# A change to a kernel

A Trainium2 kernel in raw Bass. Each change is traced through the code before it is run; then its result is given, and at the end why.

## The inputs

From the reference program:

~~~python
D_MODEL = 1024
BATCH = 1
SEQ = 256
DEPTH = 2
HGRN_HEADS = 4
HGRN_DIM = 128
HGRN_WIDTH = HGRN_HEADS * HGRN_DIM
RET_HEADS = 4
RET_DIM = 128
RET_WIDTH = RET_HEADS * RET_DIM
SWA_Q_HEADS = 8
SWA_KV_HEADS = 2
SWA_DIM = 64
SWA_Q_WIDTH = SWA_Q_HEADS * SWA_DIM
SWA_KV_WIDTH = SWA_KV_HEADS * SWA_DIM
WINDOW = 128
SWA_BLOCK = 128
N_BRANCHES = 3
CHUNK = 64
ROPE_THETA = 10000.0
N_MEM = 256
X_HEADS = 4
X_DIM = D_MODEL // X_HEADS
PEER_HEADS = 8
PEER_N_KEYS = 128
PEER_N_EXPERTS = PEER_N_KEYS * PEER_N_KEYS
PEER_TOPK = 16
PEER_QDIM = 256
PEER_HALF = PEER_QDIM // 2
PEER_TOK_BLOCK = 128
EPS = 1e-6
NEG_BIG = -1e30
TINY = 1e-30
IN_SIZES = (HGRN_WIDTH,) * 4 + (RET_WIDTH,) * 4 + (SWA_Q_WIDTH, SWA_KV_WIDTH, SWA_KV_WIDTH, N_BRANCHES * D_MODEL)
IN_COLS = int(sum(IN_SIZES))
IN_SPLITS = tuple(int(c) for c in np.cumsum(IN_SIZES)[:-1])
kernel_name = 'hybrid_hgrn2_retnet_swa_peer'
_drawn_inputs = setup_inputs
def setup_inputs(seed: int = 0) -> dict:
    key = jax.random.key(seed)
    ks = jax.random.split(key, 24)
    f32 = jnp.float32
    nrm = lambda k, shape, scale: jax.random.normal(k, shape, f32) * scale
    gain = lambda k, shape: 1.0 + 0.02 * jax.random.normal(k, shape, f32)
    offset = jax.random.randint(ks[2], (BATCH, 1), 0, 4096, dtype=jnp.int32)
    positions = offset + jnp.arange(SEQ, dtype=jnp.int32)[None, :]
    return {
        'x': nrm(ks[0], (BATCH, SEQ, D_MODEL), 1.0),
        'mem': nrm(ks[1], (BATCH, N_MEM, D_MODEL), 1.0),
        'positions': positions,
        'ln_mix': gain(ks[3], (DEPTH, D_MODEL)),
        'w_in': nrm(ks[4], (DEPTH, D_MODEL, IN_COLS), D_MODEL ** -0.5),
        'lb_param': nrm(ks[5], (DEPTH, HGRN_WIDTH), 1.0),
        'hgrn_norm': gain(ks[6], (DEPTH, HGRN_WIDTH)),
        'swa_sinks': nrm(ks[7], (DEPTH, SWA_Q_HEADS), 0.5),
        'w_br_hgrn': nrm(ks[8], (DEPTH, HGRN_WIDTH, D_MODEL), HGRN_WIDTH ** -0.5),
        'w_br_ret': nrm(ks[9], (DEPTH, RET_WIDTH, D_MODEL), RET_WIDTH ** -0.5),
        'w_br_swa': nrm(ks[10], (DEPTH, SWA_Q_WIDTH, D_MODEL), SWA_Q_WIDTH ** -0.5),
        'w_out': nrm(ks[11], (DEPTH, D_MODEL, D_MODEL), D_MODEL ** -0.5),
        'ln_xq': gain(ks[12], (DEPTH, D_MODEL)),
        'ln_xkv': gain(ks[13], (DEPTH, D_MODEL)),
        'w_xq': nrm(ks[14], (DEPTH, D_MODEL, D_MODEL), D_MODEL ** -0.5),
        'w_xk': nrm(ks[15], (DEPTH, D_MODEL, D_MODEL), D_MODEL ** -0.5),
        'w_xv': nrm(ks[16], (DEPTH, D_MODEL, D_MODEL), D_MODEL ** -0.5),
        'w_xo': nrm(ks[17], (DEPTH, D_MODEL, D_MODEL), D_MODEL ** -0.5),
        'ln_ffn': gain(ks[18], (DEPTH, D_MODEL)),
        'peer_wq': nrm(ks[19], (DEPTH, D_MODEL, PEER_HEADS * PEER_QDIM), D_MODEL ** -0.5),
        'peer_keys': nrm(ks[20], (DEPTH, 2, PEER_HEADS, PEER_N_KEYS, PEER_HALF), PEER_HALF ** -0.5),
        'peer_u': nrm(ks[21], (DEPTH, PEER_N_EXPERTS, D_MODEL), D_MODEL ** -0.5),
        'peer_v': nrm(ks[22], (DEPTH, PEER_N_EXPERTS, D_MODEL), PEER_HEADS ** -0.5),
        'ln_final': gain(ks[23], (D_MODEL,)),
    }
def setup_inputs(seed=0):
    import zlib
    import numpy as np
    out = dict(_drawn_inputs(seed))
    spreads = {}
    factors = {'swa_sinks': 4.165, 'ln_xq': 3.651, 'ln_xkv': 3.042, 'ln_final': 2.904}
    for name, (base, spread) in spreads.items():
        noise = np.random.default_rng([zlib.crc32(name.encode()), seed]).standard_normal(out[name].shape)
        drawn = base * np.exp(spread * noise) if base else spread * noise
        out[name] = jnp.asarray(drawn.astype(out[name].dtype))
    for name, factor in factors.items():
        out[name] = (out[name] * factor).astype(out[name].dtype)
    return out
~~~

## The kernel

This version passes the check below. Parts that the changes do not touch are left out, as marked.

~~~python
from contextlib import ExitStack
import numpy as np
import concourse.bass as bass
from concourse import mybir
ALU = mybir.AluOpType
ACT = mybir.ActivationFunctionType
AX = mybir.AxisListType
F32 = mybir.dt.float32
F32R = mybir.dt.float32r
BF16 = mybir.dt.bfloat16
I32 = mybir.dt.int32
U32 = mybir.dt.uint32
P = 128
# ... lines 14 to 16 left out
NT = T // P
DEPTH = 2
EPS = 1e-6
TINY = 1e-30
NEG_BIG = -1e30
HEADS = 4
SWA_DIM = 64
N_MEM = 256
XH = 4
PH = 8
# ... lines 27 to 33 stand in the diff
BATCHES = T // BATCH
# ... lines 35 to 41 stand in the diff
G_BR0, G_LATE, G_BR1, G_BR2 = 15, 16, 17, 18
G_BR = (G_BR0, G_BR1, G_BR2)
G_OUT, G_XK, G_XQ, G_XV, G_XO = 19, 21, 23, 25, 27
G_WQ = 29
G_AHEAD = 33
G_MAIN = G_AHEAD + AHEAD // SLOTS
N_MAIN = (NK - AHEAD) // 2
G_TAIL = G_MAIN + N_MAIN
N_TAIL = AHEAD // SLOTS
GROUPS = G_TAIL + N_TAIL
# ... lines 52 to 60 left out
def lay_constants():
# ... lines 62 to 67 left out
    def rotation(dim):
        r = np.zeros((P, P), f)
# ... lines 70 to 77 left out
    decay = np.zeros((P, HEADS, 3 * P))
# ... lines 79 to 83 left out
    level = np.zeros((P, 7, P), np.int32)
    for i, m in enumerate(LEVELS[1:8]):
        level[:, i] = (s // (2 * m) == t // (2 * m)) & ((s // m) % 2 == 0) & ((t // m) % 2 == 1)
    window = np.zeros((P, 3 * P), f)
# ... lines 88 to 94 left out
def build(nc, a):
    ctx = ExitStack()
    with ctx:
        def sb(name, shape, dt=F32):
            return ctx.enter_context(nc.sbuf_tensor(name, shape, dt))
        sems = {}
        def sem(name):
            if name not in sems:
                sems[name] = ctx.enter_context(nc.semaphore(name))
            return sems[name]
        x = sb("x", [P, KC, T])
        ring = sb("ring", [P, SLOTS, D])
# ... lines 107 to 113 stand in the diff
        iota_f = sb("iota_f", [P, P])
        ones = sb("ones", [P, P])
        zeros = sb("zeros", [P, P], BF16)
        smalls = sb("smalls", [P, DEPTH, 44])
        small = sb("small", [P, 44])
        gains = {"mix": 0, "xq": 8, "xkv": 16, "ffn": 24}
        hgain = small[:, 32:36]
        sink = small[:, 36:44]
        lower_all = sb("lower_all", [P, DEPTH, HEADS])
        low = sb("low", [P, HEADS])
        oml = sb("oml", [P, HEADS])
        gfin = sb("gfin", [P, KC])
        eps = sb("eps", [P, 1])
        rinv = sb("rinv", [P, T])
        minv = sb("minv", [P, N_MEM])
        negm = sb("negm", [P, 8])
        mx = sb("mx", [P, 8])
        rsum = sb("rsum", [P, 8])
        esink = sb("esink", [P, 8])
        arena = sb("arena", [P, 27392])
        def part(at, *shape, dt=F32, of=arena):
            n = int(np.prod(shape)) // (2 if dt is BF16 else 1)
            v = of[:, at:at + n]
            if of is arena and dt is not F32:
                v = v.bitcast(dt)
            if len(shape) == 1:
                return v
            names = "abcd"[:len(shape)]
            return v.rearrange(f"p ({' '.join(names)}) -> p {' '.join(names)}",
                               **{k: n for k, n in zip(names, shape)})
# ... lines 144 to 147 left out
        rv = part(4608, NT, 512)
# ... lines 149 to 152 left out
        hi = part(9728, NT, 512)
# ... lines 154 to 156 left out
        wv = part(14336, NT, P)
# ... lines 158 to 189 left out
        xv = part(18688, NT, D)
        keys = part(20736, 2 * PH, NK)
        actv = part(0, AHEAD, T)
        kscore = part(10240, 2, NT, SLOTS, NK)
        pq = part(14336, 2 * SLOTS, T)
        cand = part(16640, PH, TOPK * TOPK)
        candw = part(18688, PH, TOPK * TOPK)
        hot = part(20736, P, TOPK, dt=BF16)
        cidx = part(21760, PH, TOPK, dt=U32)
        cij = part(21888, 2, P, dt=U32)
        cijb = part(22144, 2, P, dt=BF16)
        cbest = part(22272, NT, PH, TOPK)
        gsum = part(22528, NT, PH)
        work = part(22784, NT, SLOTS, NK)
# ... lines 204 to 215 stand in the diff
        branch_r = [part(0, 3, HEADS, T, of=o_r), part(3072, 3, HEADS, T, of=o_r)]
        mn_r = [part(0, KC, N_MEM, of=o_r), part(2048, KC, N_MEM, of=o_r)]
        xo_r = mn_r
        hr = [h_r[:, 0], h_r[:, 1]]
        gated_r = [part(0, 2, T, of=o_r), part(512, 2, T, of=o_r)]
        bank = ctx.enter_context(nc.psum_tensor("banks", [P, 8, 512], F32))
        four = bank[:, 0:4, :]
        def pview(b, banks, pattern, **k):
            return bank[:, b:b + banks, :].rearrange("p b n -> p (b n)").rearrange(pattern, **k)
        def tile_out(n):
# ... lines 226 to 232 stand in the diff
            return ap.unsqueeze(axis).to_broadcast(s)
        def loaded(eng, g, s):
            eng.wait_ge(sem(f"slot{s}_loaded"), (g + 1) * 16)
        def used(eng, g, s):
            eng.wait_ge(sem(f"slot{s}_used"), g + 2)
        block = ctx.enter_context(nc.Block())
        @block.sync
        def _(sp):
            for dst, src in ((x[:, :, :], a["x"]), (mem, a["mem"]), (smalls[:, :, :], a["small"]),
                             (lbp, a["lb"]), (gfin[:, :], a["gfin"]), (freq[:, :], a["c_freq"]), (ident[:, :], a["c_ident"]), (iota_f[:, :], a["c_iota"])):
                sp.dma_start(dst, src).then_inc(sem("consts"), 16)
            def load(g, s):
                sp.dma_start(ring[:, s, :], a["stream"][bass.ds(g * SLOTS + s, 1)].rearrange("a p n -> (a p) n")
                             ).then_inc(sem(f"slot{s}_loaded"), 16)
# ... lines 247 to 251 left out
            with sp.Fori(0, DEPTH) as l:
                def gate_tile(j, parity):
                    sp.wait_ge(sem("multiplied"), l * NK + j * GB - GB)
                    sp.dma_start(gate_tiles[:, parity], a["gates"][:, :, bass.ds(j * GB, GB), :].rearrange("c p b t -> p c b t")
                                 ).then_inc(sem(f"gate{parity}_loaded"), 16)
                def refills(g, slots=range(SLOTS)):
                    for s in slots:
                        refill(l * GROUPS + g, s)
                with sp.Fori(1, G_MAIN + 1) as g:
                    refills(g)
                for parity in range(2):
                    sp.wait_ge(sem(f"gates_kept{parity}"), l * 128 + 144)
                sp.dma_start(gate_tiles[:, 0], a["gates"][:, :, 0:GB, :].rearrange("c p b t -> p c b t")
                             ).then_inc(sem("gate0_loaded"), 16)
                refills(G_MAIN + 1)
                sp.dma_start(gate_tiles[:, 1], a["gates"][:, :, GB:2 * GB, :].rearrange("c p b t -> p c b t")
                             ).then_inc(sem("gate1_loaded"), 16)
                with sp.Fori(0, N_MAIN // 8 - 1) as i:
                    for r in range(2):
                        for k in range(4):
                            refills(G_MAIN + 2 + 4 * r + k + i * 8)
# ... lines 273 to 275 left out
                gate_tile(N_MAIN // 4, 0)
                for k in range(2, -1, -1):
                    refills(G_TAIL - k)
                with sp.Fori(0, N_TAIL // 4 - 1) as i:
                    for r in range(2):
                        refills(G_TAIL + 1 + r * 2 + i * 4, (0, 1))
                        gate_tile(N_MAIN // 4 + 1 + r + i * 2, 1 - r)
                        refills(G_TAIL + 1 + r * 2 + i * 4, (2, 3))
                        refills(G_TAIL + 2 + r * 2 + i * 4)
                refills(GROUPS - 3, (0, 1))
                gate_tile(NK // GB - 1, 1)
                refills(GROUPS - 3, (2, 3))
                refills(GROUPS - 2)
                refills(GROUPS - 1)
                refills(GROUPS)
# ... lines 291 to 294 left out
        @block.gpsimd
        def _(pool):
            def low_part(g, s):
                pool.wait_ge(sem(f"high{s}"), g + 1)
                pool.tensor_tensor(w_lo[:, s, :], ring[:, s, :], w_hi[:, s, :], ALU.subtract
                                   ).then_inc(sem(f"low{s}"), 1)
# ... lines 301 to 311 stand in the diff
        def _(pe):
            pe.wait_ge(sem("consts"), N_CONST)
            pe.wait_ge(sem("setup_dve"), 2)
            pe.sem_inc(sem("spread"), 2)
            for s in range(SLOTS):
                pe.sem_inc(sem(f"slot{s}_used"), 1)
            def rms_sums(src, chunks, ready, at, out):
                pe.wait_ge(ready, at)
# ... lines 320 to 323 left out
            def rms_pairs(at):
                for k in range(KC):
                    if k % 2 == 0:
                        pe.wait_ge(sem("squared"), at + k // 2 + 1)
                    m = pe.matmul(bank[:, 6, 0:T], ones[:, :], square[:, k, :], start=(k == 0), stop=(k == KC - 1))
                m.then_inc(sem("summed"), 1)
            with pe.Fori(0, DEPTH) as l:
                def ev(name, n=1, per=1):
                    pe.wait_ge(sem(name), l * per + n)
                def settle():
                    pe.sem_inc(sem("pe_settled"), 1)
                def wait_tile(g, s):
                    pe.wait_ge(sem(f"low{s}"), l * GROUPS + g + 1)
# ... lines 337 to 356 left out
                def token_pair(g, s, n, src):
                    wait_tile(g, s)
                    wait_tile(g, s + 1)
                    for t in range(NT):
# ... lines 361 to 372 left out
                def groups(g0, count, n0, tile, src):
                    settle()
                    with pe.Fori(0, count) as i:
                        group(g0 + i, n0 + i * SLOTS, tile, src)
                rms_pairs(l * SQUARES)
                with pe.Fori(0, 2) as i:
# ... lines 379 to 429 left out
                def window_turn(half):
                    ev("win_probs", half + 1, 2)
                    for j in range(4):
                        for n in range(3):
                            m = pe.transpose(bank[:, j, n * P:(n + 1) * P], wp[:, j, n * P:(n + 1) * P], ident[:, :])
# ... lines 435 to 461 left out
                def level(i, left=left, right=right):
                    ev("level_ready", i + 1, 9)
                    for j in range(HEADS * NT):
# ... lines 465 to 503 left out
                settle()
                with pe.Fori(0, 2) as i:
# ... lines 506 to 515 left out
                for hd in range(XH):
                    all_free(T_XQ + 2 * hd + 2)
                    for t in range(NT):
# ... lines 519 to 522 left out
                settle()
                with pe.Fori(0, 2) as i:
# ... lines 525 to 527 left out
                for hd in range(XH):
                    for t in range(NT):
                        for c in range(2):
                            m = pe.transpose(xt[:, hd, c, t * P:(t + 1) * P],
                                             xp[:, hd * 2 + t, c * P:(c + 1) * P], ident[:, :])
# ... lines 533 to 542 left out
                def square_sum(k):
                    pe.wait_ge(sem("squared"), l * SQUARES + 5 + k + 1)
                    return pe.matmul(bank[:, 6, 0:T], ones[:, :],
                                     square[:, k, :] if isinstance(k, int) else
                                     square[:, bass.ds(k, 1), :].rearrange("p a t -> p (a t)"),
                                     start=False, stop=True, skip_group_check=True)
                pe.matmul(bank[:, 6, 0:T], zeros[:, :], bc(zeros[:, :], 1, 2), start=True, stop=True)
                with pe.Fori(0, 2) as i:
# ... lines 551 to 556 left out
                def key_scores(i, r):
                    pe.wait_ge(sem("bank_free"), l * TILES + T_WQ + (i * 2 + r + 1) * SLOTS + 2)
                    pe.wait_ge(sem("keys_out"), l * 4 + i * 2 + r + 1)
                    for t in range(NT):
                        for k in range(SLOTS):
                            m = pe.matmul(bank[:, 2 * r + t, k * P:(k + 1) * P],
                                          pq[:, r * SLOTS + k, t * P:(t + 1) * P],
                                          keys[:, bass.ds((i * 2 + r) * SLOTS + k, 1), :].rearrange("p a n -> p (a n)"),
# ... lines 565 to 567 left out
                settle()
                with pe.Fori(0, 2) as i:
# ... lines 570 to 576 left out
                def up(g, s, b, parity):
                    wait_tile(g, s)
                    pe.wait_ge(sem("up_free"), l * NK + b + 1)
                    for k in range(KC):
                        m = product3(tile_out(parity), weights(s, k), [v[:, k, :] for v in hr], k == 0, k == KC - 1)
                    m.then_inc(sem(f"slot{s}_used"), 1)
                def up_group(i):
                    for s in range(SLOTS):
                        up(G_AHEAD + i, s, i * SLOTS + s, s)
# ... lines 586 to 599 stand in the diff
                    for t in range(BATCH):
# ... lines 601 to 616 stand in the diff
                    for t in range(NT):
                        for u, v in ((0, 0), (1, 0), (0, 1)):
                            for half in range(2):
                                m = pe.matmul(bank[:, 2 * t + half, :], gated_r[v][:, parity, t * P:(t + 1) * P],
                                              (w_hi, w_lo)[u][:, s, half * 512:(half + 1) * 512],
                                              start=False, stop=True, skip_group_check=True)
                    m.then_inc(sem(f"slot{s}_used"), 1)
                settle()
                with pe.Fori(0, N_MAIN) as i:
                    for r in range(2):
                        up(G_MAIN + i, 2 * r, AHEAD + i * 2 + r, r)
                        down(G_MAIN + i, 2 * r + 1, i * 2 + r, r)
                settle()
                with pe.Fori(0, N_TAIL) as i:
                    for s in range(SLOTS):
                        down(G_TAIL + i, s, NK - AHEAD + i * SLOTS + s, s % 2)
                pe.wait_ge(sem("up_free"), l * NK + NK + 2)
                for t in range(NT):
                    ev(f"y_out{t}")
                    for k in range(KC):
                        m = pe.transpose(bank[:, 4 + k // 2, (k % 2) * T + t * P:(k % 2) * T + (t + 1) * P],
                                         y_rows[:, t, k * P:(k + 1) * P], ident[:, :])
# ... lines 639 to 642 left out
        def _(act):
# ... lines 644 to 661 left out
            for parity in range(2):
                act.sem_inc(sem(f"gates_kept{parity}"), 16)
# ... lines 664 to 671 left out
            with act.Fori(0, DEPTH) as l:
                def ev(name, n=1, per=1):
                    act.wait_ge(sem(name), l * per + n)
                def copied(n):
                    act.wait_ge(sem("bank_free"), l * TILES + n + 2)
                def split_next(g, s):
                    used(act, l * GROUPS + g, s)
                    high_part(l * GROUPS + g + 1, s)
                def parts(src, dst, made, at, per, done):
                    ev(made, at, per)
# ... lines 682 to 692 left out
                def evac(g, s, dst):
                    used(act, l * GROUPS + g, s)
                    act.activation(dst, tile_out(s).rearrange("p (a t) -> p a t", a=dst.shape[1]), ACT.Copy
                                   ).then_inc(sem("bank_free"), 1)
                    high_part(l * GROUPS + g + 1, s)
# ... lines 698 to 700 left out
                def evac_groups(g0, count, out):
                    with act.Fori(0, count) as i:
# ... lines 703 to 706 left out
                def by_feature(dst):
                    return lambda n: dst[:, bass.ds(n, 1), :]
                def evac_pair(g, s, pair, dst, cols=2 * P):
                    ev("token_half", pair + 1, PAIRS)
                    act.activation(dst(0), tile_out(0)[:, 0:cols], ACT.Copy).then_inc(sem("bank_free"), 1)
                    used(act, l * GROUPS + g, s)
                    act.activation(dst(1), tile_out(1)[:, 0:cols], ACT.Copy).then_inc(sem("bank_free"), 1)
                    act.sem_inc(sem(f"slot{s + 1}_used"), 1)
                    high_part(l * GROUPS + g + 1, s)
                    high_part(l * GROUPS + g + 1, s + 1)
                def evac_tokens(g, pair, dst, n0=0):
                    for s in (0, 2):
                        evac_pair(g, s, pair + s // 2,
                                  lambda t: dst[:, t, bass.ds((n0 + s) * P, 2 * P)])
# ... lines 721 to 844 left out
                act.dma_start(keys, a["keys"][bass.ds(l, 1)].rearrange("a p g n -> (a p) g n")
# ... lines 846 to 853 left out
                with act.Fori(0, 2) as i:
# ... lines 855 to 869 left out
                with act.Fori(0, 2) as i:
# ... lines 871 to 881 left out
                def gelu(g, s, parity, slot):
                    used(act, l * GROUPS + g, s)
                    act.activation(actv[:, slot, :] if isinstance(slot, int) else
                                   actv[:, bass.ds(slot, 1), :].rearrange("p a t -> p (a t)"),
                                   tile_out(parity), ACT.Gelu).then_inc(sem("up_free"), 1)
                    high_part(l * GROUPS + g + 1, s)
                def gelu_group(i):
                    for s in range(SLOTS):
                        gelu(G_AHEAD + i, s, s, i * SLOTS + s)
                with act.Fori(0, 10) as i:
                    gelu_group(i)
                ev("keys_read", 6, 4)
                with act.Fori(10, PURE) as i:
                    gelu_group(i)
# ... lines 896 to 904 stand in the diff
                    act.activation(chunk[:, :, at:at + BATCH],
                                   bank[:, 6 + parity, :].rearrange("p (t b) -> p b t", t=BATCH), ACT.Copy
                                   ).then_inc(sem("spread_free"), 1)
                per_chunk = CHUNK // BATCH
                with act.Fori(0, MIXED) as i:
                    for q in range(WOVEN):
                        for j in batches_of(q):
                            kept = sem(f"gates_kept{j // per_chunk % 2}")
                            chunk = stage[:, j // per_chunk % 2]
                            if j % per_chunk == 0:
                                act.wait_ge(kept, l * 128 + i * 64 + j // per_chunk // 2 * 16 + 16)
                            spread_out(i * (BATCHES // MIXED) + j, j % 2, chunk, j % per_chunk * BATCH)
                            if j % per_chunk == per_chunk - 1:
# ... lines 918 to 926 stand in the diff
                                   ).then_inc(sem("gated_high"), 1)
                gated_high(0, 0)
                with act.Fori(0, N_MAIN) as i:
                    for r in range(2):
                        gated_high(i * 2 + r + 1, 1 - r)
                        gelu(G_MAIN + i, 2 * r, r, TURN + i * 2 + r)
                        split_next(G_MAIN + i, 2 * r + 1)
                def tail(i, last):
                    for s in range(SLOTS):
                        if not (last and s == SLOTS - 1):
                            gated_high(NK - AHEAD + i * SLOTS + s + 1, (s + 1) % 2)
                        split_next(G_TAIL + i, s)
                with act.Fori(0, N_TAIL - 1) as i:
# ... lines 940 to 946 left out
        def _(dve):
            chained = [0]
            def link(ins):
                chained[0] += 1
                ins.then_inc(sem("setup_chain"), 1)
                dve.wait_ge(sem("setup_chain"), chained[0])
            dve.sem_inc(sem("x_ready"), 1)
            dve.memset(eps[:, :], EPS)
            dve.memset(zeros[:, :], 0.0)
            dve.memset(ones[:, :], 1.0).then_inc(sem("setup_dve"), 1)
            dve.wait_ge(sem("consts"), N_CONST)
            dve.tensor_copy(iota[:, :], iota_f[:, :]).then_inc(sem("setup_dve"), 1)
# ... lines 959 to 967 left out
            for d in range(1, DEPTH):
                link(dve.tensor_tensor(top, top, lbp[:, d, :], ALU.add))
            link(dve.reciprocal(top, top))
            for d in range(DEPTH):
                link(dve.tensor_tensor(lbp[:, d, :], lbp[:, d, :], top, ALU.mult))
            link(dve.tensor_copy(lower_all[:, 0, :], lbp[:, 0, :]))
            for d in range(1, DEPTH):
                link(dve.tensor_tensor(lower_all[:, d, :], lower_all[:, d - 1, :], lbp[:, d, :], ALU.add))
# ... lines 976 to 978 left out
            link(dve.reciprocal(minv[:, :], minv[:, :]))
            def scaled(n, gain, done, then=None):
                dve.wait_ge(sem("rooted"), n + 1)
                dve.reciprocal(rinv[:, :], rinv[:, :]).then_inc(sem("inverted"), 1)
                dve.wait_ge(sem("inverted"), n + 1)
                for k in range(KC):
                    dve.scalar_tensor_tensor(h[:, k, :], x[:, k, :], gain[:, k:k + 1], rinv[:, :],
                                             ALU.mult, ALU.mult).then_inc(sem(done), 1)
# ... lines 987 to 990 left out
            with dve.Fori(0, DEPTH) as l:
                chained = [0]
                def link(ins):
                    chained[0] += 1
                    ins.then_inc(sem("chain"), 1)
                    dve.wait_ge(sem("chain"), l * CHAIN + chained[0])
                def ev(name, n=1, per=1):
                    dve.wait_ge(sem(name), l * per + n)
                def settle():
                    dve.sem_inc(sem("settled"), 1)
                def out_of_banks(n):
                    dve.wait_ge(sem("bank_free"), l * TILES + n + 2)
                def low_of(dst, src, hi, high, at, per, done):
                    ev(high, at, per)
# ... lines 1005 to 1009 left out
                link(dve.tensor_copy(small[:, :], smalls[:, bass.ds(l, 1), :].rearrange("p a n -> p (a n)")))
                link(dve.tensor_copy(low[:, :], lower_all[:, bass.ds(l, 1), :].rearrange("p a n -> p (a n)")))
                link(dve.tensor_scalar(oml[:, :], low[:, :], -1.0, 1.0, ALU.mult, ALU.add))
# ... lines 1013 to 1022 left out
                for n in range(2):
                    link(dve.tensor_scalar(ang, posf, freq[:, n:n + 1], None, ALU.mult))
                    for dst, quarter in ((sinb, 0.0), (cosb, 0.25)):
                        link(dve.tensor_scalar(turn, ang, 1 / two_pi, quarter, ALU.mult, ALU.add))
                        link(dve.tensor_scalar(turn, turn, magic, None, ALU.add))
                        link(dve.tensor_scalar(turn, turn, magic, None, ALU.subtract))
                        link(dve.scalar_tensor_tensor(red, turn, -c1, ang, ALU.mult, ALU.add))
                        link(dve.scalar_tensor_tensor(red, turn, -c2, red, ALU.mult, ALU.add))
                        link(dve.scalar_tensor_tensor(red, turn, -c3, red, ALU.mult, ALU.add))
                        link(dve.tensor_scalar(red, red, quarter * two_pi, pi, ALU.add, ALU.min))
                        dve.tensor_scalar(dst[:, n, :], red, -pi, None, ALU.max).then_inc(sem("angles"), 1)
                        ev("angles", 2 * n + (1 if quarter == 0 else 2), 4)
                def rope(dst, rotated, tmp, n, tiles):
                    link(dve.tensor_tensor(tmp, rotated, bc(sinb[:, n, :], 1, tiles), ALU.mult))
                    link(dve.tensor_tensor(dst, dst, bc(cosb[:, n, :], 1, tiles), ALU.mult))
                    return dve.tensor_tensor(dst, dst, tmp, ALU.add)
# ... lines 1039 to 1045 left out
                link(dve.tensor_tensor(rgs, rgs, rg, ALU.mult))
# ... lines 1047 to 1049 left out
                dve.tensor_tensor(st, bank[:, 0:4, 0:3 * P], decay, ALU.mult).then_inc(sem("ret_decayed"), 1)
# ... lines 1051 to 1054 left out
                link(dve.reciprocal(rrms, rrms))
                link(dve.tensor_tensor(rrms, rrms, pview(6, 2, "p (h t) -> p h t", h=HEADS), ALU.mult))
                dve.tensor_tensor(rrms, rrms, rgs, ALU.mult).then_inc(sem("ret_out"), 1)
# ... lines 1058 to 1064 left out
                def window_softmax(half, between=None):
                    ev("win_scored", half + 1, 2)
                    link(dve.scalar_tensor_tensor(wp, bank[:, 0:4, 0:3 * P], SWA_DIM ** -0.5, bc(window, 1, 4),
                                                  ALU.mult, ALU.add))
                    link(dve.tensor_reduce(mx2[:, :, 0], wp[:, :, 0:P], AX.X, ALU.max))
                    link(dve.tensor_reduce(mx2[:, :, 1], wp[:, :, P:3 * P], AX.X, ALU.max))
                    sk = bc(sink[:, half * 4:half * 4 + 4], 2, 2)
                    link(dve.tensor_tensor(mx2, mx2, sk, ALU.max))
                    link(dve.tensor_tensor(esink[:, :].rearrange("p (j t) -> p j t", t=2), sk, mx2, ALU.subtract))
                    dve.tensor_scalar(negm[:, :], mx[:, :], -1.0, None, ALU.mult).then_inc(sem("win_max"), 1)
# ... lines 1075 to 1094 left out
                dve.scalar_tensor_tensor(cum, small_f, 1.0, cum, ALU.max, ALU.mult).then_inc(sem("forget"), 1)
                dve.sem_inc(sem("level_ready"), 1)
                def log_sums():
                    ev("log_forget")
                    link(dve.scalar_tensor_tensor(cum, small_f, float(-60 * np.log(2.0) / 2.0 ** 60), cum,
                                                  ALU.mult, ALU.add))
# ... lines 1101 to 1104 left out
                def span_of(m):
                    c = halves(cum, m)
                    dve.tensor_tensor(halves(span, m)[:, :, 0, :], bc(c[:, :, 0, m - 1], 2, m), c[:, :, 0, :],
                                      ALU.subtract).then_inc(sem("span_ready"), 1)
                def take_level(i):
                    ev("level_scored", i + 1, 9)
                    if i == 0:
                        return dve.tensor_tensor(st2, scored, bc(bc(ident[:, :], 1, 2), 1, HEADS), ALU.mult)
                    settle()
                    return dve.copy_predicated(st2, bc(bc(level_mask[:, i - 1, :], 1, 2), 1, HEADS), scored)
# ... lines 1115 to 1121 left out
                for i, m in enumerate(LEVELS):
# ... lines 1123 to 1127 left out
                    dve.tensor_tensor(halves(left, m)[:, :, 0, :], halves(kin, m)[:, :, 0, :],
                                      halves(span, m)[:, :, 0, :], ALU.mult)
                    link(dve.tensor_tensor(halves(right, m)[:, :, 1, :], halves(qin, m)[:, :, 1, :],
                                           halves(span, m)[:, :, 1, :], ALU.mult))
                    dve.sem_inc(sem("level_ready"), 1)
                    if i < 8:
                        c = halves(cum, m)
                        link(dve.tensor_tensor(c[:, :, 1, :], c[:, :, 1, :], bc(c[:, :, 0, m - 1], 2, m), ALU.add))
# ... lines 1136 to 1140 left out
                def gate_branch(b, tiles=range(SLOTS)):
                    g0 = GATES_OF[b]
                    ev("gates_ready", b + 1, 3)
                    for s in tiles:
                        used(dve, l * GROUPS + G_BR[b], s)
# ... lines 1146 to 1148 left out
                        if b == 0:
                            dve.tensor_tensor(o, y, g, ALU.mult).then_inc(sem("bank_free"), 1)
                        else:
                            dve.tensor_tensor(g, y, g, ALU.mult).then_inc(sem("bank_free"), 1)
# ... lines 1153 to 1155 left out
                            dve.tensor_tensor(o, o, g, ALU.add).then_inc(sem("mixed_ready"), 1)
# ... lines 1157 to 1160 left out
                link(dve.tensor_tensor(hgs, hgs, hg, ALU.mult))
                for hd in range(HEADS):
                    ins = dve.tensor_scalar(hgs[:, hd, :], hgs[:, hd, :], hgain[:, hd:hd + 1], None, ALU.mult)
# ... lines 1164 to 1166 left out
                link(dve.tensor_tensor(summed, summed, hgs, ALU.mult))
                ev("hgrn_rooted")
                link(dve.reciprocal(rinv[:, :], rinv[:, :]))
                dve.tensor_tensor(hgo, summed, bc(rinv[:, :], 1, HEADS), ALU.mult).then_inc(sem("hgrn_out"), 1)
# ... lines 1171 to 1176 left out
                settle()
                for k in range(KC):
                    dve.scalar_tensor_tensor(mem[:, k, :], mem[:, k, :], gain["xkv"][:, k:k + 1], minv[:, :],
                                             ALU.mult, ALU.mult).then_inc(sem("mn_made"), 1)
                    used(dve, l * GROUPS + G_OUT + k // SLOTS, k % SLOTS)
                    dve.tensor_tensor(x[:, k, :], x[:, k, :], tile_out(k), ALU.add).then_inc(sem("bank_free"), 1)
# ... lines 1183 to 1187 left out
                def add_tiles(g0, n0):
                    with dve.Fori(0, 2) as i:
                        for s in range(SLOTS):
                            used(dve, l * GROUPS + g0 + i, s)
                            o = x[:, bass.ds(i * SLOTS + s, 1), :].rearrange("p a t -> p (a t)")
                            dve.tensor_tensor(o, o, tile_out(s), ALU.add).then_inc(sem("bank_free"), 1)
# ... lines 1194 to 1197 left out
                link(dve.tensor_reduce(mx[:, :], four.rearrange("p b (c m) -> p (b c) m", c=2), AX.X, ALU.max))
                dve.tensor_scalar(negm[:, :], mx[:, :], -(2 * P) ** -0.5, None, ALU.mult).then_inc(sem("x_max"), 1)
                ev("x_exp", 8, 8)
                link(dve.reciprocal(rsum[:, :], rsum[:, :]))
                dve.tensor_tensor(xp, xp, bc(rsum[:, :], 2, N_MEM), ALU.mult).then_inc(sem("x_probs"), 1)
# ... lines 1203 to 1206 left out
                settle()
                add_tiles(G_XO, T_XO)
                normalised(2, gain["ffn"])
                def top16(rows, read=None):
# ... lines 1211 to 1214 left out
                    settle()
                    every(lambda vals, ids, data, work: dve.max(out=vals[:, 0:8], in_=data))
                    settle()
# ... lines 1218 to 1223 left out
                    settle()
                    every(lambda vals, ids, data, work: dve.max(out=vals[:, 8:16], in_=work))
                    settle()
                    every(lambda vals, ids, data, work: dve.max_index(ids[:, 8:16], vals[:, 8:16], work))
                for q in range(4):
                    ev("keys_out", q + 3, 4)
                    top16([(best[:, t, 2 * q + k // 2, k % 2, :], idx[:, t, 2 * q + k // 2, k % 2, :],
                            kscore[:, q % 2, t, k, :], work[:, t, k, :]) for t in range(NT) for k in range(SLOTS)],
                          "keys_read")
                for t in range(NT):
                    link(dve.tensor_copy(idxb[:, t], idx[:, t]))
                    link(dve.tensor_tensor(cand.rearrange("p h (i j) -> p h i j", i=TOPK),
                                           bc(best[:, t, :, 0, :], 3, TOPK), bc(best[:, t, :, 1, :], 2, TOPK), ALU.add))
                    top16([(cbest[:, t, hd], cidx[:, hd], cand[:, hd], candw[:, hd]) for hd in range(PH)])
                    link(dve.tensor_copy(gsum[:, t], cbest[:, t, :, 0]))
                    dve.tensor_tensor(cbest[:, t], cbest[:, t], bc(gsum[:, t], 2, TOPK), ALU.subtract
                                      ).then_inc(sem("cand_max"), 1)
                    cflat = cidx.rearrange("p h k -> p (h k)")
                    dve.tensor_single_scalar(cij[:, 0, :], cflat, 4, ALU.logical_shift_right)
                    link(dve.tensor_single_scalar(cij[:, 1, :], cflat, 15, ALU.bitwise_and))
                    link(dve.tensor_copy(cijb, cij))
                    for side in range(2):
                        link(dve.tensor_tensor(hot, bc(cijb[:, side, :], 2, TOPK), bc(iota[:, 0:TOPK], 1, P), ALU.is_equal))
# ... lines 1247 to 1264 stand in the diff
                def low_part(g, s):
                    dve.wait_ge(sem(f"high{s}"), l * GROUPS + g + 1)
                    dve.tensor_tensor(w_lo[:, s, :], ring[:, s, :], w_hi[:, s, :], ALU.subtract
# ... lines 1268 to 1277 stand in the diff
                    if not (isinstance(m, int) and m == 0):
                        dve.wait_ge(sem("gated"), l * NK + m)
                    dve.tensor_tensor(product.rearrange("p (c t) -> p c t", c=CHUNKS),
                                      a3.rearrange("p (c t) -> p c t", c=CHUNKS), gate_tiles[:, parity, :, b, :], ALU.mult
                                      ).then_inc(sem("multiplied"), 1)
                def gated_low(m, parity):
                    dve.wait_ge(sem("gated_high"), l * NK + m + 1)
# ... lines 1285 to 1292 stand in the diff
                low_part(G_MAIN, 1)
                dve.wait_ge(sem("up_free"), l * NK + AHEAD + 2)
                ev("gate0_loaded", 16, 128)
                multiply(0, TURN, 0, 0)
                gated_low(0, 0)
                def main(i, last):
                    for r in range(16):
                        n, g = i * 16 + r, G_MAIN + i * 8 + r // 2
                        used(dve, l * GROUPS + g - 1 + r % 2, 3 - 2 * (r % 2))
                        if r % 8 == 7:
                            dve.wait_ge(sem(f"gate{1 - r // 8}_loaded"), l * 128 + i * 16 + 16 * (1 + r // 8))
                        multiply(n + 1, 0 if last and r == 15 else TURN + n + 1, (r + 1) // 8 % 2, (r + 1) % 8)
                        low_part(g + r % 2, 2 - 2 * (r % 2))
                        gated_low(n + 1, (r + 1) % 2)
                        low_part(g + r % 2, 3 - 2 * (r % 2))
                with dve.Fori(0, N_MAIN // 8 - 1) as i:
                    main(i, False)
                main(N_MAIN // 8 - 1, True)
                settle()
                low_part(G_TAIL, 2)
                def tail(i, last):
                    for r in range(16):
                        s, g = r % 4, G_TAIL + i * 4 + r // 4
                        n = NK - AHEAD + i * 16 + r
                        if not (last and r == 15):
# ... lines 1318 to 1324 stand in the diff
                            low_part(g, 3)
                        elif not (last and r > 12):
                            low_part(g + 1, s - 1)
                with dve.Fori(0, N_TAIL // 4 - 1) as i:
                    tail(i, False)
                tail(N_TAIL // 4 - 1, True)
                for s in range(SLOTS):
                    used(dve, l * GROUPS + GROUPS - 1, s)
                dve.tensor_copy(y_rows[:, 1, :], bank[:, 2:4, :].rearrange("p b n -> p (b n)")).then_inc(sem("y_out1"), 1)
                for b in range(4):
                    ev("y_turned", b + 1, 4)
                    o = x[:, 2 * b:2 * b + 2, :]
                    ins = dve.tensor_tensor(o, o, bank[:, 4 + b, :].rearrange("p (c t) -> p c t", c=2), ALU.add)
# ... lines 1338 to 1340 left out
def kernel(x, mem, positions, ln_mix, w_in, lb_param, hgrn_norm, swa_sinks, w_br_hgrn, w_br_ret, w_br_swa, w_out,
# ... lines 1342 to 1351 left out
    stream = np.empty(((DEPTH * GROUPS + 1) * SLOTS, P, D), f)
    keys = np.empty((DEPTH, P, 2 * PH, NK), f)
    pair = np.concatenate([np.r_[j * SWA_DIM:(j + 1) * SWA_DIM, (j + 4) * SWA_DIM:(j + 5) * SWA_DIM] for j in range(4)])
    for l in range(DEPTH):
        out = stream[l * GROUPS * SLOTS:(l + 1) * GROUPS * SLOTS]
# ... lines 1357 to 1362 left out
        for g, part in ((G_RQ, rq), (G_RK, rk), (G_RV, rv), (G_RG, rg), (G_SQ, sq[:, pair]), (G_HF, hf), (G_HQ, hq),
                        (G_HI, hi), (G_HG, hg), (G_GATE, gl[:, :late]), (G_LATE, gl[:, late:]), (G_XK, w_xk[l]), (G_XV, w_xv[l]), (G_OUT, w_out[l]),
                        (G_XQ, w_xq[l]), (G_XO, w_xo[l]), (G_WQ, peer_wq[l])):
            put(g, tiles(np.asarray(part)))
        for s, part in enumerate((sv, sv, sk, sk)):
            put(G_SKV, tiles(part), s)
        for b, part in enumerate((w_br_ret[l], np.asarray(w_br_swa[l])[pair], w_br_hgrn[l])):
            t = tiles(np.asarray(part)).reshape(4, 2, P, 512).transpose(0, 2, 1, 3).reshape(4, P, D)
            put(G_BR[b], t)
        keys[l] = np.asarray(peer_keys[l]).transpose(3, 1, 0, 2).reshape(P, 2 * PH, NK)
        u = np.asarray(peer_u[l]).reshape(NK, NK, KC, P).transpose(1, 3, 2, 0).reshape(NK, P, D)
        v = np.asarray(peer_v[l]).reshape(NK, NK, D).transpose(1, 0, 2)
        put(G_AHEAD, np.roll(u[:AHEAD], TURN, axis=0))
        m = out[G_MAIN * SLOTS:G_TAIL * SLOTS].reshape(N_MAIN, SLOTS, P, D)
        m[:, 0::2] = u[AHEAD:].reshape(N_MAIN, 2, P, D)
        m[:, 1::2] = v[:NK - AHEAD].reshape(N_MAIN, 2, P, D)
        put(G_TAIL, v[NK - AHEAD:])
    stream[DEPTH * GROUPS * SLOTS:] = stream[:SLOTS]
# ... lines 1381 to 1397 left out
    aps["gates"] = nc.dram_tensor("gates_dram", (CHUNKS, P, NK, CHUNK), F32, kind="Internal").ap()
# ... lines 1399 to 1403 left out
~~~

## The check

Each version is built for the chip and then run in the instruction-level simulator with its race detector on. The run must end, and the outputs must be finite and agree with the reference within bounds. A version can fail by a data race, a semaphore race, a deadlock, NaN or inf, wrong values, a read of memory that it has not written, or a refusal by the build. The simulator fills memory that was never written with NaN and refuses most reads of bytes that still belong to an earlier tile.

## Change 1, to the kernel above

~~~diff
--- before.py
+++ after.py
@@ -27,7 +27,7 @@
 TOPK = 16
 NK = 128
 SLOTS = 4
-AHEAD = 80
+AHEAD = 96
 BATCH = 4
 CHUNK = 16
 CHUNKS = T // CHUNK
@@ -35,7 +35,8 @@
 GB = 8
 PURE = 12
 MIXED = 2
-WOVEN = 12
+ALONE = PURE * SLOTS + 2
+WOVEN = 20
 TURN = 2 * AHEAD - NK
 G_RQ, G_RK, G_RV, G_RG, G_SQ, G_SKV, G_HF, G_HQ, G_HI, G_HG = range(10)
 G_GATE = 10
@@ -107,7 +108,9 @@
         w_hi = sb("w_hi", [P, SLOTS, D], F32R)
         w_lo = sb("w_lo", [P, SLOTS, D], F32R)
         h_r = sb("h_r", [P, 2, KC, T], F32R)
-        o_r = sb("o_r", [P, 6144], F32R)
+        with nc.sbuf_tensor("o_r", [P, 6144], F32R) as o_r:
+            pass
+        o_f = sb("o_f", [P, 6144])
         freq = sb("freq", [P, 2])
         ident = sb("ident", [P, P])
         iota = sb("iota", [P, P], BF16)
@@ -204,12 +207,12 @@
         best = part(23808, NT, PH, 2, TOPK)
         idx = part(24320, NT, PH, 2, TOPK, dt=U32)
         idxb = part(24832, NT, PH, 2, TOPK, dt=BF16)
-        sel = part(25088, NT, 3, P)
+        sel = part(22784, NT, 3, P)
         selT = part(26624, 3, T)
         one1 = part(24576, 2, BATCH, P)
         one2 = part(25600, 2, BATCH, P)
-        stage = part(20480, 2, NK, CHUNK)
-        gate_tiles = part(20480, 2, CHUNKS, GB, CHUNK)
+        stage = part(1024, 2, NK, CHUNK, of=o_f)
+        gate_tiles = part(1024, 2, CHUNKS, GB, CHUNK, of=o_f)
         y_rows = part(0, NT, D)
         product = part(24576, T)
         lbp = part(P, DEPTH, HEADS)
@@ -226,7 +229,7 @@
             return bank[:, 4 + n % 2, 0:T]
         def batches_of(q):
             n = BATCHES // MIXED
-            return range(q * n // WOVEN, (q + 1) * n // WOVEN)
+            return range(min(n, q * n // (WOVEN - 2)), min(n, (q + 1) * n // (WOVEN - 2)))
         def bc(ap, axis, n):
             s = list(ap.shape)
             s.insert(axis, n)
@@ -301,11 +304,9 @@
             for s in range(SLOTS):
                 low_part(0, s)
             with pool.Fori(0, DEPTH) as l:
-                with pool.Fori(1, G_AHEAD + PURE) as g:
+                with pool.Fori(1, G_AHEAD + PURE + 1) as g:
                     for s in range(SLOTS):
                         low_part(l * GROUPS + g, s)
-                low_part(l * GROUPS + G_AHEAD + PURE, 0)
-                low_part(l * GROUPS + G_AHEAD + PURE, 1)
                 for s in range(SLOTS):
                     low_part(l * GROUPS + GROUPS, s)
         @block.tensor
@@ -586,14 +587,15 @@
                 settle()
                 with pe.Fori(0, PURE) as i:
                     up_group(i)
-                ev("selected", NT, NT)
-                for t in range(NT):
+                def selection_turn(t):
+                    ev("selected", t + 1, NT)
                     for n in range(3):
-                        m = pe.transpose(bank[:, 6 + t, n * P:(n + 1) * P], sel[:, t, n, :], ident[:, :])
+                        m = pe.transpose(bank[:, t, n * P:(n + 1) * P], sel[:, t, n, :], ident[:, :])
                     m.then_inc(sem("sel_turned"), 1)
                 ev("keys_out", 6, 4)
-                for b in range(4):
-                    pe.matmul(bank[:, b, :], zeros[:, :], bc(zeros[:, :], 1, 4), start=True, stop=True)
+                for t in range(NT):
+                    up(G_AHEAD + PURE, t, PURE * SLOTS + t, t)
+                    selection_turn(t)
                 def spread(j, parity):
                     pe.wait_ge(sem("hot_ready"), l * BATCHES + j + 1)
                     pe.wait_ge(sem("spread_free"), l * BATCHES + j + 1)
@@ -601,16 +603,18 @@
                         m = pe.matmul(bank[:, 6 + parity, t * P:(t + 1) * P], one1[:, parity, t, :], one2[:, parity, t, :],
                                       start=True, stop=True)
                     m.then_inc(sem("spread"), 1)
-                ev("sel_turned_out", 2, 2)
                 settle()
                 with pe.Fori(0, MIXED) as i:
                     for q in range(WOVEN):
                         for j in batches_of(q):
                             spread(i * (BATCHES // MIXED) + j, j % 2)
-                        up(G_AHEAD + PURE + q // SLOTS + i * (WOVEN // SLOTS), q % SLOTS, PURE * SLOTS + q + i * WOVEN, q)
-                settle()
-                with pe.Fori(PURE + MIXED * WOVEN // SLOTS, AHEAD // SLOTS) as i:
-                    up_group(i)
+                        up(G_AHEAD + PURE + (q + 2) // SLOTS + i * (WOVEN // SLOTS), (q + 2) % SLOTS,
+                           ALONE + q + i * WOVEN, q)
+                ev("sel_turned_out", 2, 2)
+                for b in range(4):
+                    pe.matmul(bank[:, b, :], zeros[:, :], bc(zeros[:, :], 1, 4), start=True, stop=True)
+                for q in range(ALONE + MIXED * WOVEN, AHEAD):
+                    up(G_AHEAD + q // SLOTS, q % SLOTS, q, q)
                 def down(g, s, n, parity):
                     wait_tile(g, s)
                     pe.wait_ge(sem("gated"), l * NK + n + 1)
@@ -896,9 +900,10 @@
                 ev("cand_max", NT, NT)
                 act.activation(cbest, cbest, ACT.Exp).then_inc(sem("cand_exp"), 1)
                 for t in range(NT):
+                    gelu(G_AHEAD + PURE, t, t, PURE * SLOTS + t)
                     ev("sel_turned", t + 1, 2)
                     act.activation(selT[:, :, t * P:(t + 1) * P],
-                                   bank[:, 6 + t, 0:3 * P].rearrange("p (a t) -> p a t", a=3),
+                                   bank[:, t, 0:3 * P].rearrange("p (a t) -> p a t", a=3),
                                    ACT.Copy).then_inc(sem("sel_turned_out"), 1)
                 def spread_out(j, parity, chunk, at):
                     act.wait_ge(sem("spread"), l * BATCHES + j + 3)
@@ -918,9 +923,10 @@
                                 act.wait_ge(sem("spread_free"), l * BATCHES + i * (BATCHES // MIXED) + j + 3)
                                 act.dma_start(a["gates"][bass.ds(i * (CHUNKS // MIXED) + j // per_chunk, 1)].rearrange(
                                     "c p b t -> (c p) b t"), chunk).then_inc(kept, 16)
-                        gelu(G_AHEAD + PURE + q // SLOTS + i * (WOVEN // SLOTS), q % SLOTS, q, PURE * SLOTS + q + i * WOVEN)
-                with act.Fori(PURE + MIXED * WOVEN // SLOTS, AHEAD // SLOTS) as i:
-                    gelu_group(i)
+                        gelu(G_AHEAD + PURE + (q + 2) // SLOTS + i * (WOVEN // SLOTS), (q + 2) % SLOTS, q,
+                             ALONE + q + i * WOVEN)
+                for q in range(ALONE + MIXED * WOVEN, AHEAD):
+                    gelu(G_AHEAD + q // SLOTS, q % SLOTS, q, q)
                 def gated_high(m, parity):
                     act.wait_ge(sem("multiplied"), l * NK + m + 1)
                     act.activation(gated_r[0][:, parity, :], product, ACT.Copy
@@ -1247,18 +1253,19 @@
                         hot4 = hot.rearrange("p (h k) i -> p h k i", h=PH)
                         link(dve.tensor_tensor(hot4, hot4, bc(idxb[:, t, :, side, :], 2, TOPK), ALU.mult))
                         link(dve.tensor_reduce(sel[:, t, side, :], hot, AX.X, ALU.add))
-                ev("cand_exp")
-                link(dve.tensor_reduce(gsum, cbest, AX.X, ALU.add))
-                link(dve.reciprocal(gsum, gsum))
-                for t in range(NT):
-                    dve.tensor_tensor(sel[:, t, 2, :].rearrange("p (h k) -> p h k", h=PH), cbest[:, t],
-                                      bc(gsum[:, t], 2, TOPK), ALU.mult).then_inc(sem("selected"), 1)
-                ev("sel_turned_out", 2, 2)
+                        if t == NT - 1:
+                            if side == 0:
+                                ev("cand_exp")
+                                link(dve.tensor_reduce(gsum, cbest, AX.X, ALU.add))
+                                link(dve.reciprocal(gsum, gsum))
+                            dve.tensor_tensor(sel[:, side, 2, :].rearrange("p (h k) -> p h k", h=PH), cbest[:, side],
+                                              bc(gsum[:, side], 2, TOPK), ALU.mult).then_inc(sem("selected"), 1)
                 def one_hots(j, parity):
                     dve.wait_ge(sem("spread"), l * BATCHES + j + 1)
+                    dve.tensor_tensor(one1[:, parity], bc(iota_f[:, :], 1, BATCH),
+                                      bc(selT[:, 0, bass.ds(j * BATCH, BATCH)], 2, P), ALU.is_equal)
                     for t in range(BATCH):
                         at = bass.ds(j * BATCH + t, 1)
-                        dve.tensor_scalar(one1[:, parity, t, :], iota_f[:, :], selT[:, 0, at], None, ALU.is_equal)
                         ins = dve.tensor_scalar(one2[:, parity, t, :], iota_f[:, :], selT[:, 1, at], selT[:, 2, at],
                                                 ALU.is_equal, ALU.mult)
                     ins.then_inc(sem("hot_ready"), 1)
@@ -1268,10 +1275,11 @@
                                       ).then_inc(sem(f"low{s}"), 1)
                 settle()
                 with dve.Fori(0, MIXED) as i:
+                    dve.wait_ge(sem("sel_turned_out"), l * NT + i + 1)
                     for q in range(WOVEN):
                         for j in batches_of(q):
                             one_hots(i * (BATCHES // MIXED) + j, j % 2)
-                        low_part(G_AHEAD + PURE + (q + 2) // SLOTS + i * (WOVEN // SLOTS), (q + 2) % SLOTS)
+                        low_part(G_AHEAD + PURE + 1 + q // SLOTS + i * (WOVEN // SLOTS), q % SLOTS)
                 def multiply(m, slot, parity, b):
                     a3 = actv[:, slot, :] if isinstance(slot, int) else \
                         actv[:, bass.ds(slot, 1), :].rearrange("p a t -> p (a t)")
@@ -1285,8 +1293,6 @@
                     dve.tensor_tensor(gated_r[1][:, parity, :], product, gated_r[0][:, parity, :],
                                       ALU.subtract).then_inc(sem("gated"), 1)
                 settle()
-                low_part(G_MAIN - 2, 2)
-                low_part(G_MAIN - 2, 3)
                 for s in range(SLOTS):
                     low_part(G_MAIN - 1, s)
                 low_part(G_MAIN, 0)
@@ -1318,7 +1324,7 @@
                             used(dve, l * GROUPS + g - (s == 0), (s - 1) % 4)
                             dve.wait_ge(sem("up_free"), l * NK + n + 4)
                             if r % 8 == 7:
-                                dve.wait_ge(sem(f"gate{1 - r // 8}_loaded"), l * 128 + 48 + i * 16 + 16 * (1 + r // 8))
+                                dve.wait_ge(sem(f"gate{1 - r // 8}_loaded"), l * 128 + N_MAIN * 2 + i * 16 + 16 * (1 + r // 8))
                             multiply(n + 1, i * 16 + r + 1, (r + 1) // 8 % 2, (r + 1) % 8)
                             gated_low(n + 1, (r + 1) % 2)
                         if s == 0:
~~~

### Trace

1. The diff, hunk by hunk.
   - `AHEAD` 80 to 96, `WOVEN` 12 to 20, new `ALONE = 50`.
   - `o_r` is opened and closed; a new F32 `o_f` of the same size follows.
   - `sel` moves to word 22784; `stage` and `gate_tiles` move to `o_f` words 1024 up.
   - `batches_of` divides by `WOVEN - 2`.
   - Pool takes all four slots of group `G_AHEAD + PURE`.
   - PE: `selection_turn` uses banks 0 and 1, alternating with two `up` calls; the bank zeroing moves after the woven loop; the last ups are unrolled.
   - ACT: matching `gelu` calls, and the copy reads `bank[:, t]`.
   - DVE: the weights of `sel` are made inside the last `t` trip; `one1` is one `tensor_tensor`; the `sel_turned_out` wait is per half; low parts shift; the gate wait constant becomes `N_MAIN * 2`.

2. Constants. G_MAIN = 33+24 = 57, N_MAIN = 16, G_TAIL = 73, N_TAIL = 24, GROUPS = 97, unchanged from 53+24+20. TURN = 64. `np.roll(u[:96], 64)` puts block m in slot (m+64) mod 96. Main multiplies slot 64+m for m = 0..31; the last trip uses slot 0 for m = 32, which is (32+64) mod 96. The tail uses slot k for m = 32+k. Main's gelu puts block 96+n in slot 64+n, and the tail reads it at m = 96+n. ACT runs `gated_high(n+1)` first, which waits for multiplied n+2, so slot 64+n is free. Values agree.

3. Does the wider `actv` (words 0..24576) overwrite something live? Slots 48 and 49 are words 12288..12800; `kscore` ends at 12288 and `pq` starts at 14336. Slots 50 and up are written after ACT's `ev("sel_turned", 2, 2)`. That needs `selected` 2, issued after the linked reduce of `sel[:, 1, 1]`, so reads of `cand`, `hot`, `cidx`, `cijb` and `idxb` are over. Slots 87..88 cover `cbest` and `gsum`, whose last readers are the two `selected` instructions. Slots 89..91 cover `sel` (22784..23552), whose last reader is the PE transpose that raises `sel_turned`. Slot 95 covers part of `idx`, copied by a linked instruction. Nothing live is hit. `sel` also covers `work`, whose readers are earlier DVE scans with many links between.

4. `one1` (24576..25600) covers old `idx` and `idxb`, consumed by linked DVE instructions. `sel` no longer lies there, so the early start after one turn does not overwrite unturned rows. For i = 0, j = 0..31 reads selT tokens 0..127, which ACT's first copy writes. i = 1 waits `l*2 + 2` and reads 128..255.

5. Operands of the new `one1` write: `bc(iota_f, 1, 4)` is [P,4,128], `bc(selT[:,0,4 tokens], 2, 128)` is [P,4,128], output [P,4,128]. All start at partition 0 in SBUF. The last `one2` carries the increment, on the in-order Vector queue, and the `spread` wait above protects both buffers from PE.

6. Is `cbest` exponentiated before use? `cand_max` reaches two in trip t = 1, ACT then raises `cand_exp`, and DVE waits for it at side 0. Links stay at two, executed once, so the `CHAIN` count is unchanged. `sel[:, 0, 0:2]` comes from trip 0. Side 1 runs after `sel[:, 1, 1]`. So `selected` 1 and 2 each cover their three rows.

7. Banks. PE waits `keys_out` 6 before banks 0 and 1 are used, so scores are evacuated. ACT reads bank t after `sel_turned`, while PE works in banks 4, 5 and 1. Could zeroing collide with that read? `ev("sel_turned_out", 2, 2)` stands before it. The zeroing writes start=True on banks 0..3, and no other matmul hits them until `down`, which accumulates. The Trainium skill's PSUM page says a later non-first matmul adds where the bit is set, so starting from zero is right.

8. Up indices. t = 0, 1 gives 48, 49 in banks 4, 5. q = 0 gives 50, slot 2 of group PURE. q = 19, i = 1 gives 89, group PURE+22-12, i.e. relative 22, slot 1. The remainder is 90..95. `up_free` starts two ahead and ACT's gelu order is identical. Parity continues evenly because 20 is even.

9. Batches: n = 32. q = 0 gives 0..0; q = 9 gives 16..16; q = 17 gives 30, 31; q = 18 and 19 are empty. All 32 appear once in all three engines.

10. Low parts. Pool now ends at relative group 12, all slots. DVE does 13..17, then 18..22, then `G_MAIN - 1` (23), then G_MAIN 0 and 1. No tile is missing or doubled. Handover on `low{s}`: DVE's first waits for `high` of group 13, which follows `used` of group 12, hence Pool's increment. Ordered.

11. Deadlock? DVE q = 2 needs the high of group 13 slot 2, made after gelu 50 at ACT q = 0. PE q = 2 needs group 13 slot 0, made at DVE q = 0. At q = 19, DVE needs ACT q = 17, which needs a PE tile from DVE q = 15. Before the loop, PE up 48, turn 0, up 49, turn 1 matches ACT's gelu 48, copy, gelu 49, copy. DVE reaches both `selected` marks without waiting on the turns. No cycle.

12. `o_f` and `o_r`: equal sizes, consecutive, so the released 24576 bytes per partition are taken again. `gated_r` uses words 0..1024; `stage` and `gate_tiles` use 1024..5120. Could stage meet `xo_r` (0..4096) still being read? ACT writes stage after `spread`, whose matmuls come after the cross-attention matmuls; the tensor page says matmuls start and complete in program order. The gate load waits for `gates_kept` at `l*128 + 144`, all eight stores of each parity plus the initial 16. Next layer's `branch_r` writes by ACT follow `gated_high(127)`, which waits for the last multiply. Use of a handle after its context closes is left open here; the `o_f` allocation keeps the bytes reserved.

13. Gate waits: tail i = 0, r = 7 waits gate1 at 32+16 = 48, tile 5; r = 15 waits gate0 at 64, tile 6; i = 5, r = 7 waits 128, tile 15. On SP, the loop runs one trip (refills +2..+9), `gate_tile(4, 0)`, then refills +14..+16; lines 273 to 275 are left out, so groups +10..+13 rest on them. The tail gives tiles 5..14 and then 15.

14. `product` (24576) reuses `one1` after `up_free` reaches AHEAD + 2. Those gelus follow ups issued after all spreads, so PE's reads are complete.

15. Weighing. The riskiest new access is the F32 alias of `o_r`, ordered by the `gates_kept`, `spread` and `multiplied` waits; the next is the bank 0 and 1 turn, closed by `keys_out` 6 and `sel_turned_out` 2. Every traced suspicion closed. What remains is the use of the closed `o_r` handle and the few omitted lines. The forecast is a pass.

Verdict before the run: it passes the check (chance of passing: 82 in 100).

### Result

The version passed the check.

## Why change 1 passed

A near version failed with a data race:

~~~text
RaceCondition: Single-core race (core 0)
WRITE(arena) without proper synchronization with prior op READ(arena) which is PE instruction #4639, but this WRITE is only synchronized with PE instructions through #4613.
Prior Instruction I-5044 :  PE Matmult out=[dt.float32@banks_set+640:[[4096, 128], [1, 128]]] in=[dt.float32@ident_set:[[128, 128], [1, 128]], dt.float32@arena_set+25600:[[27392, 128], [1, 128]]] start_tensor_calc=True stop_tensor_calc=True is_transpose=True tile_size=(128, 128) tile_position=(0, 0) 
[cut]
~~~

From that version to this one:

~~~diff
--- before.py
+++ after.py
@@ -208,5 +208,5 @@
         idx = part(24320, NT, PH, 2, TOPK, dt=U32)
         idxb = part(24832, NT, PH, 2, TOPK, dt=BF16)
-        sel = part(25088, NT, 3, P)
+        sel = part(22784, NT, 3, P)
         selT = part(26624, 3, T)
         one1 = part(24576, 2, BATCH, P)
~~~

It could most easily have broken at `one_hots`. Before the change DVE passed `ev("sel_turned_out", 2, 2)`, so both turns of `sel` were finished before any one-hot was written. Now pass i = 0 waits only for `l * NT + i + 1`, which is the first turn.

The line that keeps this right is `sel = part(22784, NT, 3, P)`. `sel` takes words 22784 to 23552, while `one1` and `one2` together take 24576 to 26624.

The near version kept `part(25088, NT, 3, P)`, words 25088 to 25856. Its message names a PE transpose reading `arena_set+25600`, which there is `sel[:, 1, 1, :]`. The same word starts `one2`, so the cut writer is likely `one2[:, 0, 0, :]` of batch 0. The write was ordered with PE only through #4613 and the read is #4639, 26 later. That likely fits the 24 matmuls of the second `up` plus two transposes, if `product3` issues three.

The new place reuses `work`, whose top-16 scans precede on DVE behind links. The `actv` slots 89 to 91 lie there too; ACT fills them only after `ev("sel_turned", t + 1, 2)` at t = 1. The rule, from the message, is that a write must be ordered after every earlier read of its bytes.

On a chip. No chip run of this version is shown, and a pass in the simulator leaves that open.

The trace in hindsight. The forecast was right. Step 4 decided it: with `sel` away from `one1`, "the early start after one turn does not overwrite unturned rows". It checked only `one1` by range. The near message points at word 25600, the start of `one2`, which the new `sel` clears as well. Step 3 gave the other half, that slots 89 to 91 wait for the second turn.

No step's conclusion proves wrong here. Step 7's list of PE banks is incomplete: after the first copy, PE can already run spreads in banks 6 and 7 while ACT copies bank 1. These are other banks, so the conclusion stands.

Step 15 ranked the `o_f` alias as the riskiest access and did not name this one. The pass settles, for the build and simulator only, the use of the closed `o_r` handle left open in step 12. Step 13 rested on left-out lines for groups +10 to +13; the pass shows that they fit.

To carry over. When a wait for all parts of a transfer is split into one wait per part, compare the words of the parts not yet read with every buffer written after the first wait.
